# A change to a kernel

A Trainium2 kernel in raw Bass. Each change is traced through the code before it is run; then its result is given, and at the end why.

## The inputs

From the reference program:

~~~python
D_MODEL = 1024
BATCH = 1
SEQ = 512
DEPTH = 1
N_ATTN_HEADS = 8
HEAD_DIM = 64
ATTN_WIDTH = N_ATTN_HEADS * HEAD_DIM
N_CONV_GROUPS = 8
CONV_GROUP_DIM = 64
CONV_WIDTH = N_CONV_GROUPS * CONV_GROUP_DIM
CONV_KSIZE = 3
D_FF = 2816
Q_BLOCK = 128
N_SUBLAYERS = 3
N_MOD = 3
EPS = 1e-6
FFN_RES_WEIGHT = 0.5
MIX_IN_WIDTH = 3 * CONV_WIDTH + 3 * ATTN_WIDTH + 2 * D_MODEL
CHUNK = 64
PLE_DIM = 256
GMLP_GROUPS = 8
GMLP_GROUP_DIM = 128
GMLP_WIDTH = GMLP_GROUPS * GMLP_GROUP_DIM
GMLP_BLOCK = 128
FOX_HEADS = 16
FOX_HEAD_DIM = 64
FOX_WIDTH = FOX_HEADS * FOX_HEAD_DIM
CONV_WIDTH_2 = 3
N_BRANCH = 2
IN_COLS = 2 * GMLP_WIDTH + 3 * FOX_WIDTH + FOX_HEADS + N_BRANCH * D_MODEL
_drawn_inputs = setup_inputs
def setup_inputs(seed=0):
    out = dict(first_inputs(seed))
    for name, value in second_inputs(seed + 1).items():
        if name != "x":
            out[name + "_2"] = value
    return out
def setup_inputs(seed=0):
    import zlib
    import numpy as np
    out = dict(_drawn_inputs(seed))
    spreads = {}
    factors = {'norm1_g': 8.0,
     'norm2_g': 6.278,
     'b_merge': 8.0,
     'norm3_g': 45.82,
     'norm_mix_g_2': 4.313,
     'gmlp_ln_g_2': 8.0,
     'gmlp_ln_b_2': 8.0,
     'norm_ffn_g_2': 12.215,
     'conv_b_2': 12.459,
     'norm_ple_g_2': 200.0,
     'norm_final_g_2': 22.534,
     'gmlp_b_s_2': 3.014,
     'p_2': 8.0,
     'w_ple_2': 8.0,
     'w_ple_gate_2': 8.0}
    for name, (base, spread) in spreads.items():
        noise = np.random.default_rng([zlib.crc32(name.encode()), seed]).standard_normal(out[name].shape)
        drawn = base * np.exp(spread * noise) if base else spread * noise
        out[name] = __import__('jax').numpy.asarray(drawn.astype(out[name].dtype))
    for name, factor in factors.items():
        out[name] = (out[name] * factor).astype(out[name].dtype)
    return out
~~~

## The kernel

This version passes the check below. Parts that the changes do not touch are left out, as marked.

~~~python
from contextlib import ExitStack
import concourse.bass as bass
from concourse import mybir
F32 = mybir.dt.float32
F32R = mybir.dt.float32r
ACT = mybir.ActivationFunctionType
ALU = mybir.AluOpType
AX_X = mybir.AxisListType.X
P = 128
S = 512
D = 1024
DT = D // P
DFF = 2816
FT = DFF // P
ST = S // P
HD = 64
AW = 512
AT = AW // P
# ... lines 19 to 21 left out
RING = 4
LEAD = 3
SLOT = 8 * P
FFN_PARTS = [(0, 12, (6, 6)), (12, 10, (5, 5))]
Q_OFF = {3: 0, 2: 512, 0: 896, 1: 1024}
K_OFF = {0: 0, 1: 512, 3: 896, 2: 1024}
PACK = 1280
T_PARTS = [((0,), 0, 512), ((1, 3), 512, 512), ((2,), 1024, 256)]
B_DENSE, B_S, B_T, B_O = 0, 1, 4, 7
# ... lines 31 to 42 left out
    for _, tiles, _ in FFN_PARTS:
# ... lines 44 to 46 left out
def build(nc, a, out):
    AT_ = plan()
    N_CHUNKS = AT_["end"]
    ctx = ExitStack()
    with ctx:
# ... lines 52 to 65 left out
        uh = place("uh", [P, DT * S], F32R)
        ul = place("ul", [P, DT * S], F32R)
        raw = place("raw", [P, RING * SLOT], F32)
        wh = place("wh", [P, RING * SLOT], F32R)
        wl = place("wl", [P, RING * SLOT], F32R)
        ident = place("ident", [P, P], F32)
# ... lines 72 to 76 left out
        cols = place("cols", [P, 3 * P], F32)
# ... lines 78 to 83 left out
        tmp = place("tmp", [P, 2 * S], F32)
# ... lines 85 to 94 left out
        xtok = place("xtok", [P, ST * D], F32, base_addr + 4 * DT * S)
        vrow = place("vrow", [P, 3 * P], F32, base_addr + 8 * DT * S)
# ... lines 97 to 102 left out
        prod = place("prod", [P, 2 * S], F32, rows(24))
# ... lines 104 to 140 left out
        nbf = place("nbf", [16, 1], F32, rows(13) + 1024)
# ... lines 142 to 156 left out
        ps = ctx.enter_context(nc.psum_tensor("ps", [P, 8 * S], F32))
        def bank(b, c0=0, w=S, p0=0, p1=P):
            return ps[p0:p1, b * S + c0:b * S + c0 + w]
# ... lines 160 to 171 left out
        VROWS = (120, 120, 100)
# ... lines 173 to 176 left out
        w_lo = sem("w_lo")
        chunk_done = sem("chunk_done")
# ... lines 179 to 189 left out
        vec_ld, x_ld = sem("vec_ld"), sem("x_ld")
        wada_ld = [sem(f"wada_ld{k}") for k in range(DT // 2)]
        col_tr, col_ready = sem("col_tr"), sem("col_ready")
# ... lines 193 to 202 left out
        F = Sems("ffn", "pre step gate prod hi lo res")
        ORDER = {"ffn1": 0, "ffn2": 1, "ffn3": 2, "merge1": 0, "merge2": 1}
        A = {"att1": Sems("att1", "q_hi q_lo k_hi k_lo vt v_tr v_hi v_lo f s s_free p t t_hi t_lo av o_hi o_lo na e ln sp c"),
             "att2": Sems("att2", "q_hi q_lo k_hi k_lo vt v_tr v_hi v_lo f f_tr f_tok s s_free nm ri p t t_hi t_lo av o_hi o_lo ncm")}
        CV = Sems("conv1", "c v y hi lo init")
        MG = Sems("merge", "sa sb t1 t2 sum hi lo")
        FG = Sems("fgate", "y ny e ln sp cum hi init done")
        G = Sems("gmlp", "stat aggr sd rinv ld0 ld1 mask0 mask w_tr w_hi w_lo n1 n2 n3 v_hi v_lo mix z bs a a_hi a_lo")
# ... lines 211 to 215 left out
        RES_ROUND = {"ffn1": 1, "out1": 2, "ffn2": 3, "out2": 5, "ffn3": 6}
        FFN_NORM = {"ffn1": 0, "ffn2": 2, "ffn3": 4}
        N_VECS, N_SETUP = 18, 10
# ... lines 219 to 232 left out
        def _(sp):
            def load(c, it, src):
                r, kt = c % RING, src.shape[1]
# ... lines 236 to 262 left out
            def load_merge(name, w_gates, ga0, w_a, w_b):
                nb = AT_[name]
                with sp.Fori(0, DT) as m:
# ... lines 266 to 268 left out
                    load(nb + 3, 4 * m, weight(w_b, 0, w_b.shape[0] // P, m * P))
            def load_square(name, w, col0=0):
                nb = AT_[name]
# ... lines 272 to 277 stand in the diff
                 a["b_merge"][0, 0], a["b_merge"][0, 1], a["c"][0]),
                (a["conv_w_2"][0, 0], a["conv_w_2"][0, 1], a["norm_mix_g_2"][0], a["norm_ffn_g_2"][0],
                 a["norm_ple_g_2"][0], a["final_g"]),
                (a["conv_w_2"][0, 2], a["conv_b_2"][0], a["conv_w"][0, 0], a["conv_w"][0, 1], a["conv_w"][0, 2]),
            )):
                r = 0
                for v in parts:
                    k = v.shape[0] // P
                    sp.dma_start(vrow[r:r + k, t * P:(t + 1) * P], v.rearrange("(r c) -> r c", c=P)).then_inc(vec_ld, 16)
                    r += k
# ... lines 288 to 295 stand in the diff
            wm = a["w_mix_in"][0]
            load_attention("att1", 4, wm, 3 * AW, 4 * AW, 5 * AW, 0)
            nb = AT_["conv1"]
            with sp.Fori(0, AT // 2) as i:
# ... lines 300 to 305 left out
            load(AT_["fgate"], 0, weight(wi, 0, DT, 5 * D))
            load_attention("att2", 8, wi, 2 * D, 3 * D, 4 * D, D)
            nb = AT_["zu"]
# ... lines 309 to 315 left out
            with sp.Fori(0, DT // 2) as i:
                for s in range(4):
                    w, kt = (a["w_ple_gate_2"][0], DT) if s % 2 == 0 else (a["w_ple_2"][0], 2)
                    load(nb + s, 4 * i, weight(w, 0, kt, 256 * i + (s // 2) * P))
            for b in range(ST):
                sp.wait_ge(FN["y"], 2 * b + 2)
                sp.dma_start(out[0, b * P:(b + 1) * P, :], yout[:, b * D:(b + 1) * D]).then_inc(out_done, 16)
            sp.wait_ge(out_done, 16 * ST)
        @block.tensor
        def _(pe):
            def mm3(dst, lh, ll, rh, rl, first, last):
                pe.matmul(dst, lh, rh, start=first, stop=False, skip_group_check=True)
                pe.matmul(dst, lh, rl, start=False, stop=False, skip_group_check=True)
                return pe.matmul(dst, ll, rh, start=False, stop=last, skip_group_check=True)
            def dense(c, it, b, kt, xh, xl, k0=0, first=True, last=True, ready=None):
                r = c % RING
                pe.wait_ge(w_lo, RING + c + 1 + it)
                for k in range(kt):
                    if ready is not None:
                        pe.wait_ge(ready[0], ready[1] + k + 1)
                    w = slice(r * SLOT + k * P, r * SLOT + (k + 1) * P)
# ... lines 337 to 342 stand in the diff
                pe.wait_ge(ssq_add, 9 * q + 10)
                pe.matmul(bank(B_O), mean_w[:, :], ssq[:, :], start=True, stop=True).then_inc(ms_done, 1)
# ... lines 345 to 357 stand in the diff
                        pe.wait_ge(s_["res"], 2 + r0 + DT)
                    with pe.Fori(0, DT // 2) as i:
                        for mm in range(2):
                            if part == 0:
                                pe.wait_ge(s_["res"], r0 + mm + 1 + 2 * i)
                            else:
                                pe.wait_ge(h_new, 8 * q + mm + 1 + 2 * i)
                            for x in range(2):
                                k0 = x * kts[0]
                                dense(db + 2 * mm + x, 4 * i, 4 + mm, kts[x], ah, al, k0, x == 0, x == 1,
                                      (s_["lo"], 2 + n0 + j0 + k0) if mm == 0 else None)
# ... lines 369 to 376 left out
            def scores(t, A_, g, hh, kind):
                for i in (3, 2, 0, 1):
# ... lines 379 to 385 left out
                    mm = pe.matmul(bank(B_S, Q_OFF[i] + i * P, P), ident_r[:, :], mask[:, :], start=False, stop=True,
                                   skip_group_check=True)
                mm.then_inc(A_["s"], 1)
            def turn_probs(t, A_, hh):
                for x, (keys, _, _) in enumerate(T_PARTS):
                    for j in keys:
                        for i in range(j, ST):
                            mm = pe.transpose(bank(B_T, K_OFF[j] + (i - j) * P, P),
                                              t["pr"][:, hh * PACK + Q_OFF[i] + j * P:hh * PACK + Q_OFF[i] + (j + 1) * P],
                                              ident[:, :])
                    mm.then_inc(A_["t"], 1)
            def values(t, A_, p, hh):
                for x, (keys, _, _) in enumerate(T_PARTS):
                    pe.wait_ge(A_["t_lo"], 6 * p + (3 * hh + x + 1))
                    for j in keys:
                        v = slice(hh * 512 + j * P, hh * 512 + (j + 1) * P)
                        c = slice(K_OFF[j], K_OFF[j] + (ST - j) * P)
                        mm = mm3(bank(B_O, j * P, (ST - j) * P), t["vh"][:, v], t["vl"][:, v], t["pth"][:, c], t["ptl"][:, c],
                                 hh == 0 and j == 0, hh == 1 and x == 2)
                mm.then_inc(A_["av"], 1)
            def attention(name, t, kind, pairs, norm):
                A_, nb = A[name], AT_[name]
                def head_scores(p, hh):
                    if hh == 0:
                        pe.wait_ge(A_["q_lo"], p + 1)
                        pe.wait_ge(A_["k_lo"], p + 1)
                    pe.wait_ge(A_["s_free"], 2 * p + (hh + 1))
                    if kind == 2:
                        pe.wait_ge(A_["ncm"], 2 * p + (hh + 1))
                    scores(t, A_, p, hh, kind)
# ... lines 416 to 427 stand in the diff
                    pe.wait_ge(A_["v_lo"], p + 1)
                    pe.wait_ge(A_["f"], p + 1)
                    turn_probs(t, A_, 0)
                    if not last:
                        dense(nb + 4, 4 * p, B_DENSE, DT, uh, ul)
                    pe.wait_ge(A_["o_lo"], p + 1)
                    values(t, A_, p, 0)
                    if not last:
                        pe.wait_ge(A_["q_lo"], p + 2)
                        dense(nb + 5, 4 * p, B_DENSE, DT, uh, ul)
                    pe.wait_ge(A_["p"], 2 * p + 3)
                    turn_probs(t, A_, 1)
                    if not last:
                        head_scores(p + 1, 0)
                    values(t, A_, p, 1)
                    if kind == 2:
# ... lines 444 to 463 stand in the diff
                nb, q, n0 = AT_[name], RES_ROUND[name], DT * ORDER["merge" + name[-1]]
                with pe.Fori(0, DT // 4) as i:
                    for s in range(4):
                        pe.wait_ge(h_new, 8 * q + s - 1 + 4 * i)
                        dense(nb + s, 4 * i, 4 + s, DT, xh, xl, ready=(MG["lo"], n0 + 1) if s == 0 else None)
# ... lines 469 to 478 stand in the diff
                    pe.wait_ge(h_new, 2 + m - 3)
# ... lines 480 to 485 stand in the diff
            for v in range(2):
                for m in range(DT):
                    mm = pe.matmul(bank(6, v * DT + m, 1), ada_acc[:, v * D + m * P:v * D + (m + 1) * P],
                                   one_col[:, :], start=True, stop=True, skip_group_check=True)
            mm.then_inc(ada_red, 1)
# ... lines 491 to 495 left out
            nb = AT_["conv1"]
            with pe.Fori(0, AT // 2) as i:
                for s in range(4):
                    pe.wait_ge(CV["c"] if s % 2 == 0 else CV["v"], s // 2 + 1 + 2 * i)
                    dense(nb + s, 4 * i, s, DT, uh, ul)
            merge("merge1", (y1h, y1l), (o1h, o1l), AT, (CV["lo"], AT), (A["att1"]["o_lo"], 1 + 4))
            pe.wait_ge(mods_done, 4)
            ada_reduce(3)
            pe.wait_ge(mods_done, 5)
            project("out1", m1h, m1l)
            mean_square(2)
# ... lines 507 to 514 stand in the diff
            with pe.Fori(0, DT // 4) as i:
                for s in range(4):
                    m = 4 * i + s
                    pe.wait_ge(G["mask"], m + 1)
                    pe.wait_ge(G["w_lo"], m + 1)
                    pe.transpose(bank(4 + s % 2, 0, P), gsm[:, (s % 2) * 4 * P:(s % 2) * 4 * P + P], ident[:, :]).then_inc(G["w_tr"], 1)
                    pe.wait_ge(G["z"], m + 1)
                    dense(nb + s, 4 * i, s % 2, DT, uh, ul)
                    pe.wait_ge(G["w_lo"], m + 3)
                    pe.wait_ge(G["v_lo"], m + 2)
                    pe.wait_ge(G["bs"], m + 1)
                    for b in range(ST):
                        v = slice(b * P, (b + 1) * P)
                        w = slice((s % 2) * P, (s % 2 + 1) * P)
                        mm = mm3(bank(2 + s % 2, b * P, P), gvh[:, v], gvl[:, v], gwh[:, w], gwl[:, w], True, True)
                    mm.then_inc(G["mix"], 1)
            merge("merge2", (gah, gal), (o2h, o2l), DT, (G["a_lo"], DT + 1), (A["att2"]["o_lo"], 1 + 8))
            project("out2", m2h, m2l)
            mean_square(5)
            ffn("ffn3", True)
            mean_square(6)
            pe.wait_ge(PL["ld"], 16)
            for m in range(2):
                for b in range(ST):
                    mm = pe.transpose(bank(4 + m, b * P, P), ptok[:, b * 256 + m * P:b * 256 + (m + 1) * P], ident[:, :])
                mm.then_inc(PL["tr"], 1)
            nb = AT_["ple"]
            pe.wait_ge(PL["lo"], 2)
            with pe.Fori(0, DT // 2) as i:
                for mm_ in range(2):
                    pe.wait_ge(PL["sg"], mm_ + 1 + 2 * i)
                    dense(nb + 2 * mm_, 4 * i, 2 * mm_, DT, uh, ul, ready=u_at(5) if mm_ == 0 else None)
# ... lines 547 to 549 left out
            for b in range(ST):
                for m in range(DT):
                    mm = pe.transpose(bank(2 * b + m // 4, (m % 4) * P, P), h[:, m * S + b * P:m * S + (b + 1) * P], ident[:, :])
                mm.then_inc(FN["tr"], 1)
        @block.scalar
        def _(act):
            def split(c, it):
                r = c % RING
                w = slice(r * SLOT, (r + 1) * SLOT)
                act.wait_ge(raw_ld[r], 16 * (c // RING + 1) + 4 * it)
                act.wait_ge(chunk_done, c + 1 + it)
                act.activation(wh[:, w], raw[:, w], ACT.Copy).then_inc(w_hi, 1)
            def done(c, it):
                act.wait_ge(chunk_done, RING + c + 1 + it)
            def square_tile(q, m, r):
                act.wait_ge(h_new, m + (8 * q + 3))
                act.wait_ge(ssq_add, m + (9 * q + 1))
                act.activation(sq[:, r * S:(r + 1) * S], tile(h, m), ACT.Square).then_inc(sq_done, 1)
            def root(q):
# ... lines 569 to 575 stand in the diff
                        act.wait_ge(norm_t, 8 * k + r + 1 + 2 * i)
                        src = tmp[:, r * S:(r + 1) * S]
                        if shift is None:
                            act.activation(tile(uh, m), src, ACT.Copy).then_inc(norm_hi, 1)
                        else:
                            act.activation(tile(uh, m), src, ACT.Identity, bias=mods[:, bass.ds(2 * i + (shift + r), 1)]).then_inc(norm_hi, 1)
            def ffn(f, conv):
                s_, q, n0, r0 = F, RES_ROUND[f], FT * ORDER[f], DT * ORDER[f]
                for part, ((j0, tiles, kts), (gb, db)) in enumerate(zip(FFN_PARTS, chunks[f])):
                    if not conv:
# ... lines 586 to 588 left out
                    with act.Fori(0, tiles // 2) as i:
                        for r in range(2):
# ... lines 591 to 594 left out
                            if conv:
                                act.wait_ge(s_["prod"], 1 + n0 + j)
                                act.activation(tmp[:, buf], bank(2 * r), ACT.Identity, bias=cols[:, bass.ds(2 * i + (C_CB + j0 + r), 1)],
                                               scale=cols[:, bass.ds(2 * i + (C_CW2 + j0 + r), 1)]).then_inc(s_["pre"], 1)
                                split(c + 1 + LEAD, 4 * i)
                                done(c + 1, 4 * i)
                                act.activation(sq[:, buf], bank(2 * r + 1), ACT.Identity, bias=cols[:, bass.ds(2 * i + (C_CB + FT + j0 + r), 1)],
                                               scale=cols[:, bass.ds(2 * i + (C_CW2 + FT + j0 + r), 1)]).then_inc(s_["pre"], 1)
                                act.wait_ge(s_["step"], 4 * j + 10)
                                act.activation(tmp[:, buf], tmp[:, buf], ACT.Gelu_apprx_tanh).then_inc(s_["pre"], 1)
                            else:
                                act.wait_ge(s_["prod"], 1 + n0 + j)
                                act.activation(sq[:, buf], bank(2 * r), ACT.Silu).then_inc(s_["gate"], 1)
                                split(c + 1 + LEAD, 4 * i)
                            act.wait_ge(s_["prod"], 3 + n0 + j)
                            act.activation(tile(ah, 2 * i + r), prod[:, buf], ACT.Copy).then_inc(s_["hi"], 1)
                    with act.Fori(0, DT // 2) as i:
                        for r in range(2):
                            for x in range(2):
                                split(db + 2 * r + x + LEAD, 4 * i)
                            if part == 1:
                                square_tile(q, 2 * i + r, r)
            def attention(name, t, kind, pairs):
                A_, nb = A[name], AT_[name]
                def q_hi(c, it, p):
# ... lines 620 to 628 stand in the diff
                    act.wait_ge(A_["p"], 2 * p + (hh + 1))
                    act.activation(x0, bank(B_S, 0, PACK), ACT.Abs).then_inc(A_["na"], 1)
                    act.wait_ge(A_["na"], 2 * p + (hh + 1))
# ... lines 632 to 634 left out
                def probabilities(p, hh):
                    pr = hh * PACK
                    if kind == 1:
# ... lines 638 to 647 left out
                def turned_hi(p, hh):
                    act.wait_ge(A_["av"], 2 * p + (hh + 1))
                    for x, (_, c0, w) in enumerate(T_PARTS):
                        act.wait_ge(A_["t"], 6 * p + (3 * hh + x + 1))
                        act.activation(t["pth"][:, c0:c0 + w], bank(B_T, c0, w), ACT.Copy).then_inc(A_["t_hi"], 1)
                def body(p, last):
                    c, it = nb + 2, 4 * p
# ... lines 655 to 665 left out
                    if kind == 1:
                        act.activation(tile(cb1, p), bank(B_T + 2), ACT.Copy).then_inc(A_["f"], 1)
                    else:
                        act.activation(tmp[:, 0:S], bank(B_T + 2), ACT.Gelu_apprx_tanh).then_inc(A_["f"], 1)
# ... lines 670 to 679 left out
                    if not last:
                        split(c + 2 + LEAD, it)
                        q_hi(c + 2, it, p + 1)
                    if kind == 1:
                        probabilities(p, 1)
                    if not last:
                        split(c + 3 + LEAD, it)
                        k_hi(c + 3, it)
                    turned_hi(p, 1)
                    act.wait_ge(A_["av"], 2 * p + 3)
                    act.activation(tile(t["oh"], p), bank(B_O), ACT.Copy).then_inc(A_["o_hi"], 1)
                act.wait_ge(zeroed, 6 * kind)
# ... lines 692 to 698 stand in the diff
                    body(p, False)
                body(pairs - 1, True)
            def merge(name, mh, bias):
                s_, nb, n0 = MG, AT_[name], DT * ORDER[name]
                act.preload_act_table(ACT.Sigmoid)
                with act.Fori(0, DT) as m:
                    for s, (sg, used) in enumerate(((s_["sa"], s_["t1"]), (s_["sb"], s_["t2"]))):
                        split(nb + s + LEAD, 4 * m)
                        done(nb + s, 4 * m)
                        act.wait_ge(used, m + (n0 + 1))
                        kw = {} if bias is None else {"bias": cols[:, bass.ds(m + (bias + DT * s), 1)]}
                        act.activation(tmp[:, s * S:(s + 1) * S], bank(s), ACT.Sigmoid, **kw).then_inc(sg, 1)
                    split(nb + 2 + LEAD, 4 * m)
                    split(nb + 3 + LEAD, 4 * m)
                    act.wait_ge(s_["sum"], m + (n0 + 1))
                    act.activation(tile(mh, m), sq[:, 0:S], ACT.Copy).then_inc(s_["hi"], 1)
            def project(name):
                nb, q = AT_[name], RES_ROUND[name]
                with act.Fori(0, DT // 4) as i:
                    for s in range(4):
                        split(nb + s + LEAD, 4 * i)
                        square_tile(q, 4 * i + s, s % 2)
            for sm, n in CREDITS_ACT:
                act.sem_inc(sm, n)
# ... lines 723 to 734 stand in the diff
            attention("att1", t1, 1, 4)
            nb = AT_["conv1"]
            with act.Fori(0, AT // 2) as i:
                for r in range(2):
                    split(nb + 2 * r + LEAD, 4 * i)
                    done(nb + 2 * r, 4 * i)
                    act.wait_ge(CV["v"], 2 * i + (r + 1))
                    act.activation(sq[:, r * S:(r + 1) * S], bank(2 * r), ACT.Copy).then_inc(CV["c"], 1)
                    split(nb + 2 * r + 1 + LEAD, 4 * i)
                    act.wait_ge(CV["y"], 8 * i + (4 * r + 4))
                    act.activation(tile(y1h, 2 * i + r), ycv[:, r * S:(r + 1) * S], ACT.Copy).then_inc(CV["hi"], 1)
# ... lines 746 to 756 left out
            act.wait_ge(FG["y"], 1)
            act.activation(sq[0:16, 0:S], tmp[0:16, 0:S], ACT.Abs).then_inc(FG["ny"], 1)
            act.wait_ge(FG["ny"], 1)
# ... lines 760 to 816 left out
        def _(dve):
            def split(c, it):
                r = c % RING
                w = slice(r * SLOT, (r + 1) * SLOT)
                dve.wait_ge(w_hi, c + 1 + it)
                dve.tensor_tensor(wl[:, w], raw[:, w], wh[:, w].bitcast(F32), ALU.subtract).then_inc(w_lo, 1)
            def done(c, it):
                dve.wait_ge(chunk_done, RING + c + 1 + it)
            def clear_sum(q):
                dve.memset(ssq[:, :], 0.0).then_inc(ssq_add, 1)
            def add_square(q, m, r):
                dve.wait_ge(sq_done, m + (8 * q + 1))
                dve.wait_ge(ssq_add, m + (9 * q + 2))
                dve.tensor_tensor(ssq[:, :], ssq[:, :], sq[:, r * S:(r + 1) * S], ALU.add).then_inc(ssq_add, 1)
            def inverse(q):
                dve.wait_ge(rms_done, q + 1)
# ... lines 833 to 839 stand in the diff
                        g = gain[0][:, bass.ds(2 * i + (gain[1] + r), 1)]
                        dve.scalar_tensor_tensor(tmp[:, r * S:(r + 1) * S], tile(h, 2 * i + r), g, inv[:, :],
                                                 ALU.mult, ALU.mult).then_inc(norm_t, 1)
                    for r in range(2):
                        m = 2 * i + r
                        dve.wait_ge(norm_hi, 8 * k + r + 1 + 2 * i)
                        src = tmp[:, r * S:(r + 1) * S]
                        if shift is None:
                            dve.tensor_tensor(tile(ul, m), src, tile(uh, m).bitcast(F32), ALU.subtract).then_inc(u_ready, 1)
                        else:
                            dve.scalar_tensor_tensor(tile(ul, m), src, mods[:, bass.ds(2 * i + (shift + r), 1)],
                                                     tile(uh, m).bitcast(F32), ALU.add, ALU.subtract).then_inc(u_ready, 1)
            def modulation(n, v0, count):
                dve.wait_ge(ada_red, n)
                dve.tensor_tensor(mods[:, v0 * DT:(v0 + count) * DT], bank(6, 0, count * DT),
                                  cols[:, C_BADA + v0 * DT:C_BADA + (v0 + count) * DT], ALU.add).then_inc(mods_done, 1)
                dve.wait_ge(mods_done, n)
            def gain_of(l, c_norm, n):
                v = (3 * l + 1) * DT
                dve.scalar_tensor_tensor(gains[:, l * DT:(l + 1) * DT], mods[:, v:v + DT], 1.0, cols[:, c_norm:c_norm + DT],
                                         ALU.add, ALU.mult).then_inc(derived, 1)
# ... lines 861 to 877 left out
            def ffn(f, conv, gate):
                s_, q, n0, r0 = F, RES_ROUND[f], FT * ORDER[f], DT * ORDER[f]
                for part, ((j0, tiles, kts), (gb, db)) in enumerate(zip(FFN_PARTS, chunks[f])):
                    with dve.Fori(0, tiles // 2) as i:
                        for r in range(2):
# ... lines 883 to 905 left out
                            dve.tensor_tensor(prod[:, buf], factors[0], factors[1], ALU.mult).then_inc(s_["prod"], 1)
# ... lines 907 to 909 left out
                            dve.tensor_tensor(tile(al, 2 * i + r), prod[:, buf], tile(ah, 2 * i + r).bitcast(F32),
                                              ALU.subtract).then_inc(s_["lo"], 1)
# ... lines 912 to 920 left out
                    with dve.Fori(0, DT // 2) as i:
                        for r in range(2):
# ... lines 923 to 925 left out
                            residual(2 * i + r, 4 + r, gate, s_["res"] if part == 0 else h_new)
                            if part == 1:
                                add_square(q, 2 * i + r, r)
            def attention(name, t, kind, pairs):
                A_, nb = A[name], AT_[name]
                def q_lo(p):
                    dve.wait_ge(A_["q_hi"], p + 1)
                    for hh, (p0, p1) in enumerate(((0, HD), (HD, P))):
                        c_ = slice(hh * S, (hh + 1) * S)
# ... lines 935 to 943 stand in the diff
                def maxima(p, hh, last):
                    if kind == 1:
                        return
                    dve.wait_ge(A_["s"], 2 * p + (hh + 1))
                    for i in range(ST):
                        x = dve.tensor_reduce(small[:, M_NM + 4 * hh + i:M_NM + 4 * hh + i + 1], bank(B_S, Q_OFF[i], (i + 1) * P),
                                              AX_X, ALU.max, negate=True)
                    x.then_inc(A_["nm"], 1)
                    if not last:
                        forget_row(p, hh)
                def weights(p, hh):
                    g1 = 2 * p + (hh + 1)
                    if kind == 1:
                        x0, x1, z = t["x"][:, 0:PACK], t["x"][:, PACK:2 * PACK], bank(B_S, 0, PACK)
                        dve.wait_ge(A_["ln"], g1)
                        dve.scalar_tensor_tensor(x0, z, 0.0, x0, ALU.max, ALU.add).then_inc(A_["sp"], 1)
                        dve.wait_ge(A_["sp"], g1)
# ... lines 961 to 965 left out
                        dve.tensor_tensor(x0, z, x1, ALU.subtract).then_inc(A_["s_free"], 1)
                    else:
# ... lines 968 to 971 left out
                        for i in range(ST):
                            c = t["pr"][:, hh * PACK + Q_OFF[i]:hh * PACK + Q_OFF[i] + (i + 1) * P]
                            x = dve.tensor_scalar(c, c, small[:, ri.start + i:ri.start + i + 1], None, ALU.mult)
                        x.then_inc(A_["p"], 1)
                def turned_lo(p, hh):
                    for x, (_, c0, w) in enumerate(T_PARTS):
                        dve.wait_ge(A_["t_hi"], 6 * p + (3 * hh + x + 1))
                        dve.tensor_tensor(t["ptl"][:, c0:c0 + w], bank(B_T, c0, w), t["pth"][:, c0:c0 + w].bitcast(F32),
                                          ALU.subtract).then_inc(A_["t_lo"], 1)
                def body(p, last):
                    c, it = nb + 2, 4 * p
                    maxima(p, 0, last)
# ... lines 984 to 994 stand in the diff
                    if not last:
                        split(c + 2 + LEAD, it)
                        q_lo(p + 1)
                    if kind == 1:
                        weights(p, 1)
                    if not last:
                        split(c + 3 + LEAD, it)
                        k_lo(p + 1)
                    turned_lo(p, 1)
                    dve.wait_ge(A_["o_hi"], p + 1)
                    dve.tensor_tensor(tile(t["ol"], p), bank(B_O), tile(t["oh"], p).bitcast(F32), ALU.subtract).then_inc(A_["o_lo"], 1)
                    if kind == 2:
                        dve.wait_ge(A_["f_tr"], p + 1)
                        for b in range(ST):
                            st = bnst[:, b * 48 + p * 6:b * 48 + p * 6 + 6] if isinstance(p, int) else bnst[:, bass.ds(p * 6 + b * 48, 6)]
                            dve.bn_stats(st, bank(B_T, b * P, P)).then_inc(G["stat"], 1)
                        for b in range(ST):
                            v = vtok[:, b * D + p * P:b * D + (p + 1) * P] if isinstance(p, int) else vtok[:, bass.ds(p * P + b * D, P)]
                            x = dve.tensor_copy(v, bank(B_T, b * P, P))
                        x.then_inc(A_["f_tok"], 1)
# ... lines 1015 to 1021 stand in the diff
            def merge(name, ml):
                s_, nb, n0 = MG, AT_[name], DT * ORDER[name]
                with dve.Fori(0, DT) as m:
# ... lines 1025 to 1027 left out
                    for x, (gate, out_) in enumerate(((s_["sa"], s_["t1"]), (s_["sb"], s_["t2"]))):
                        if x == 1:
                            split(nb + 3 + LEAD, 4 * m)
                        dve.wait_ge(gate, m + (n0 + 2))
                        done(nb + 2 + x, 4 * m)
                        dve.wait_ge(s_["lo"], m + (n0 + 1))
                        dve.tensor_tensor(sq[:, x * S:(x + 1) * S], tmp[:, x * S:(x + 1) * S], bank(2 + x), ALU.mult).then_inc(out_, 1)
                    dve.wait_ge(s_["t2"], m + (n0 + 2))
                    dve.tensor_tensor(sq[:, 0:S], sq[:, 0:S], sq[:, S:2 * S], ALU.add).then_inc(s_["sum"], 1)
                    dve.wait_ge(s_["hi"], m + (n0 + 1))
                    dve.tensor_tensor(tile(ml, m), sq[:, 0:S], tile(mh_of[name], m).bitcast(F32), ALU.subtract).then_inc(s_["lo"], 1)
            def project(name, gate):
                nb, q = AT_[name], RES_ROUND[name]
                clear_sum(q)
                with dve.Fori(0, DT // 4) as i:
                    for s in range(4):
                        split(nb + s + LEAD, 4 * i)
                        done(nb + s, 4 * i)
                        residual(4 * i + s, 4 + s, gate, h_new)
                        add_square(q, 4 * i + s, s % 2)
            mh_of = {"merge1": m1h, "merge2": m2h}
# ... lines 1049 to 1067 stand in the diff
                for v in range(2):
                    acc = ada_acc[:, v * D:(v + 1) * D]
                    w = wada[:, (2 * k + v) * D:(2 * k + v + 1) * D]
                    if k == 0:
                        dve.tensor_scalar(acc, w, cact[:, 0:1], None, ALU.mult).then_inc(ada0, 1)
                    else:
                        dve.wait_ge(ada0, 2 * k + v - 1)
                        dve.scalar_tensor_tensor(acc, w, cact[:, k:k + 1], acc, ALU.mult, ALU.add).then_inc(ada0, 1)
# ... lines 1076 to 1086 left out
            for r in range(2):
                dve.memset(vcv[:, r * (S + 2):r * (S + 2) + 2], 0.0).then_inc(CV["init"], 1)
            dve.wait_ge(CV["init"], 2)
            nb = AT_["conv1"]
            with dve.Fori(0, AT // 2) as i:
                for r in range(2):
# ... lines 1093 to 1098 left out
                    dve.wait_ge(CV["v"], 2 * i + (r + 3))
                    kw = [cols[:, bass.ds(2 * i + (C_KW + x * AT + r), 1)] for x in range(3)]
                    dve.tensor_scalar(y, vcv[:, v0:v0 + S], kw[0], None, ALU.mult).then_inc(CV["y"], 1)
                    for x in (1, 2):
                        dve.wait_ge(CV["y"], 8 * i + (4 * r + x))
                        dve.scalar_tensor_tensor(y, vcv[:, v0 + x:v0 + x + S], kw[x], y, ALU.mult, ALU.add).then_inc(CV["y"], 1)
                    dve.wait_ge(CV["y"], 8 * i + (4 * r + 3))
                    dve.tensor_tensor(y, y, tile(cb1, 2 * i + r), ALU.mult).then_inc(CV["y"], 1)
                    dve.wait_ge(CV["hi"], 2 * i + (r + 1))
                    dve.tensor_tensor(tile(y1l, 2 * i + r), y, tile(y1h, 2 * i + r).bitcast(F32), ALU.subtract).then_inc(CV["lo"], 1)
# ... lines 1109 to 1112 left out
            norm(2, 2, (gains, 2 * DT), 6 * DT)
            ffn("ffn2", False, (small, M_G2))
            inverse(3)
            clear_sum(4)
            for k in range(DT):
                dve.scalar_tensor_tensor(h[:, k * S:(k + 1) * S], h[:, k * S:(k + 1) * S], cols[:, C_FIN + k:C_FIN + k + 1],
                                         inv[:, :], ALU.mult, ALU.mult).then_inc(h_new, 1)
            for k in range(DT):
                add_square(4, k, k % 2)
            norm(4, 3, (cols, C_NMIX), None)
            split(AT_["fgate"] + LEAD, 0)
# ... lines 1124 to 1130 stand in the diff
            dve.tensor_tensor_scan(sq[0:16, S:2 * S], sq[0:16, 0:S], sq[0:16, 0:S], 0.0, ALU.add, ALU.max).then_inc(FG["cum"], 1)
            dve.wait_ge(FG["hi"], 1)
            dve.tensor_tensor(ncum[32:48, :], sq[0:16, S:2 * S], ncum[0:16, :].bitcast(F32), ALU.subtract).then_inc(FG["done"], 1)
            dve.memset(onehot[:, :], 0.0).then_inc(FG["done"], 1)
            dve.wait_ge(FG["done"], 3)
            dve.tensor_copy(onehot[0:16, :], ident[0:16, 0:16]).then_inc(FG["done"], 1)
            dve.tensor_copy(onehot[32:48, :], ident[32:48, 32:48]).then_inc(FG["done"], 1)
            dve.wait_ge(FG["done"], 5)
            for hh in range(2):
                dve.tensor_scalar(ncm[hh][:, :], ncum[:, :].bitcast(F32), onehot[0:64, hh:hh + 1], None, ALU.mult).then_inc(A["att2"]["ncm"], 1)
# ... lines 1141 to 1149 left out
            with dve.Fori(0, DT // 4) as i:
                for s in range(4):
                    m = 4 * i + s
                    sm = [gsm[:, (s % 2) * 4 * P + x * P:(s % 2) * 4 * P + (x + 1) * P] for x in range(4)]
# ... lines 1154 to 1168 left out
                    dve.tensor_tensor(gwl[:, w], bank(4 + s % 2, 0, P), gwh[:, w].bitcast(F32), ALU.subtract).then_inc(G["w_lo"], 1)
# ... lines 1170 to 1216 left out
        def _(pool):
# ... lines 1218 to 1264 left out
            pool.dma_start(nbf[:, :], a["b_f_2"][0].rearrange("(h o) -> h o", o=1)).then_inc(FG["init"], 16)
# ... lines 1266 to 1268 left out
            def load_group(m, slot):
# ... lines 1270 to 1273 left out
                for x, v in enumerate((a["gmlp_ln_g_2"], a["gmlp_ln_b_2"])):
                    pool.dma_start(d[:, (1 + x) * P:(2 + x) * P], v[0:1, bass.ds(m * P, P)].partition_broadcast(P)).then_inc(ld, 16)
                pool.dma_start(d[:, 3 * P:4 * P], a["gmlp_b_s_2"][0, g1, :].partition_broadcast(P)).then_inc(ld, 16)
            def mask_group(i, slot):
                w = gsm[:, slot * 4 * P:slot * 4 * P + P]
                pool.wait_ge(G["ld0"] if slot == 0 else G["ld1"], 64 * i + 64)
                pool.tensor_tensor(w, w, gmask[:, :], ALU.mult).then_inc(G["mask"], 1)
            pool.wait_ge(A["att2"]["t"], 6 * 8)
# ... lines 1282 to 1295 stand in the diff
            pool.dma_start(fgb[:, :], a["norm_final_g_2"].rearrange("(o n) -> o n", o=1).partition_broadcast(P)).then_inc(FN["ld"], 16)
_INS = ["x", "c", "w_ada", "b_ada", "norm1_g", "ffn1_w_gu", "ffn1_w_down", "norm2_g", "w_mix_in", "b_merge", "conv_w",
        "w_conv_out", "w_attn_out", "w_out", "norm3_g", "ffn2_w_gu", "ffn2_w_down", "final_g", "p_2", "norm_mix_g_2",
# ... lines 1299 to 1315 left out
~~~

## The check

Each version is built for the chip and then run in the instruction-level simulator with its race detector on. The run must end, and the outputs must be finite and agree with the reference within bounds. A version can fail by a data race, a semaphore race, a deadlock, NaN or inf, wrong values, a read of memory that it has not written, or a refusal by the build. The simulator fills memory that was never written with NaN and refuses most reads of bytes that still belong to an earlier tile.

## Change 1, to the kernel above

~~~diff
--- before.py
+++ after.py
@@ -272,6 +272,8 @@
                 with sp.Fori(0, DT // 4) as i:
                     for s in range(4):
                         load(nb + s, 4 * i, weight(w, 0, DT, 512 * i + (col0 + s * P)))
+            sp.dma_start(xtok[:, :].rearrange("p (b n) -> p b n", b=ST),
+                         a["x"][0].rearrange("(b p) n -> p b n", p=P)).then_inc(x_ld, 16)
             n = 0
             for t, parts in enumerate((
                 (a["b_ada"][0], a["norm1_g"][0], a["norm2_g"][0], a["norm3_g"][0],
@@ -288,8 +290,6 @@
                     n += 1
                 assert r == VROWS[t]
             assert n == N_VECS
-            sp.dma_start(xtok[:, :].rearrange("p (b n) -> p b n", b=ST),
-                         a["x"][0].rearrange("(b p) n -> p b n", p=P)).then_inc(x_ld, 16)
             for k in range(DT):
                 sp.dma_start(wada[:, k * 2 * D:(k + 1) * 2 * D], a["w_ada"][0, k * P:(k + 1) * P, 0:2 * D]).then_inc(wada_ld[k // 2], 16)
             load_ffn("ffn1", a["ffn1_w_gu"][0], a["ffn1_w_down"][0])
@@ -337,6 +337,17 @@
                     x = slice((k0 + k) * S, (k0 + k + 1) * S)
                     mm = mm3(bank(b), wh[:, w], wl[:, w], xh[:, x], xl[:, x], first and k == 0, last and k == kt - 1)
                 mm.then_inc(chunk_done, 1)
+            def dense_pair(c, banks, kt, xh, xl, ready):
+                pe.wait_ge(w_lo, RING + c + 2)
+                for k in range(kt):
+                    pe.wait_ge(ready[0], ready[1] + k + 1)
+                    x = slice(k * S, (k + 1) * S)
+                    for n, b in enumerate(banks):
+                        r = (c + n) % RING
+                        w = slice(r * SLOT + k * P, r * SLOT + (k + 1) * P)
+                        mm = mm3(bank(b), wh[:, w], wl[:, w], xh[:, x], xl[:, x], k == 0, k == kt - 1)
+                        if k == kt - 1:
+                            mm.then_inc(chunk_done, 1)
             def u_at(norm):
                 return (u_ready, 2 + 8 * norm)
             def mean_square(q):
@@ -345,13 +356,19 @@
             def ffn(f, conv):
                 s_, q, n0, r0 = F, RES_ROUND[f], FT * ORDER[f], DT * ORDER[f]
                 for part, ((j0, tiles, kts), (gb, db)) in enumerate(zip(FFN_PARTS, chunks[f])):
-                    with pe.Fori(0, tiles // 2) as i:
+                    def up(i, s):
+                        if conv:
+                            pe.wait_ge(s_["step"], 4 * (j0 + s // 2) + 2 * (s % 2) + 2 + 8 * i)
+                        else:
+                            pe.wait_ge(s_["gate"] if s % 2 == 0 else s_["prod"], n0 + j0 + s // 2 + 1 + 2 * i)
+                        dense(gb + s, 4 * i, s, DT, uh, ul)
+                    if part == 0:
+                        dense_pair(gb, (0, 1), DT, uh, ul, u_at(FFN_NORM[f]))
+                        up(0, 2)
+                        up(0, 3)
+                    with pe.Fori(1 - part, tiles // 2) as i:
                         for s in range(4):
-                            if conv:
-                                pe.wait_ge(s_["step"], 4 * (j0 + s // 2) + 2 * (s % 2) + 2 + 8 * i)
-                            else:
-                                pe.wait_ge(s_["gate"] if s % 2 == 0 else s_["prod"], n0 + j0 + s // 2 + 1 + 2 * i)
-                            dense(gb + s, 4 * i, s, DT, uh, ul, ready=u_at(FFN_NORM[f]) if s == 0 and part == 0 else None)
+                            up(i, s)
                     if f == "ffn1":
                         ada_reduce(part)
                     if part == 1:
@@ -416,12 +433,14 @@
                 def body(p, last):
                     pe.wait_ge(A_["k_lo"], p + 1)
                     dense(nb + 2, 4 * p, B_DENSE, DT, uh, ul)
+                    if kind == 2:
+                        pe.wait_ge(FG["y"], 1)
                     dense(nb + 3, 4 * p, B_T + 2, DT, uh, ul)
-                    head_scores(p, 1)
                     pe.wait_ge(A_["vt"], p + 1)
                     for j in range(ST):
                         mm = pe.transpose(bank(B_T + 1, j * P, P), sq[:, j * P:(j + 1) * P], ident[:, :])
                     mm.then_inc(A_["v_tr"], 1)
+                    head_scores(p, 1)
                     pe.wait_ge(A_["p"], 2 * p + 2)
                     if kind == 2:
                         pe.wait_ge(A_["f_tok"], p + 1)
@@ -444,20 +463,22 @@
                         for j in range(ST):
                             mm = pe.transpose(bank(B_T, j * P, P), tmp[:, j * P:(j + 1) * P], ident[:, :])
                         mm.then_inc(A_["f_tr"], 1)
-                dense(nb, 0, B_DENSE, DT, uh, ul, ready=u_at(norm))
-                pe.wait_ge(A_["q_lo"], 1)
-                dense(nb + 1, 0, B_DENSE, DT, uh, ul)
+                if kind == 1:
+                    dense_pair(nb, (B_DENSE, B_T), DT, uh, ul, u_at(norm))
+                else:
+                    dense_pair(nb - 1, (B_T + 2, B_DENSE), DT, uh, ul, u_at(norm))
+                    dense(nb + 1, 0, B_T, DT, uh, ul)
                 head_scores(0, 0)
                 with pe.Fori(0, pairs - 1) as p:
                     body(p, False)
                 body(pairs - 1, True)
             def merge(name, xa, xb, kt, ready_a, ready_b):
                 s_, nb, n0 = MG, AT_[name], DT * ORDER[name]
-                for sm, v in (ready_a, ready_b):
-                    pe.wait_ge(sm, v)
                 with pe.Fori(0, DT) as m:
                     for s, free in enumerate((s_["sa"], s_["sb"], s_["t1"], s_["t2"])):
                         pe.wait_ge(free, m + (n0 + 1))
+                        if s >= 2:
+                            pe.wait_ge(*(ready_a if s == 2 else ready_b))
                         x, k = ((uh, ul), DT) if s < 2 else (xa if s == 2 else xb, kt)
                         dense(nb + s, 4 * m, s, k, x[0], x[1])
             def project(name, xh, xl):
@@ -469,10 +490,6 @@
             for sm, n in CREDITS_PE:
                 pe.sem_inc(sm, n)
             pe.wait_ge(setup, N_SETUP)
-            pe.wait_ge(vec_ld, 16 * N_VECS)
-            for t, n in enumerate(VROWS):
-                mm = pe.transpose(bank(7, t * P, n), vrow[0:n, t * P:(t + 1) * P], ident[0:n, 0:n])
-            mm.then_inc(col_tr, 1)
             pe.wait_ge(x_ld, 16)
             for m in range(DT):
                 if m >= 4:
@@ -480,6 +497,10 @@
                 for b in range(ST):
                     mm = pe.transpose(bank(m % 4, b * P, P), xtok[:, b * D + m * P:b * D + (m + 1) * P], ident[:, :])
                 mm.then_inc(x_tr, 1)
+            pe.wait_ge(vec_ld, 16 * N_VECS)
+            for t, n in enumerate(VROWS):
+                mm = pe.transpose(bank(7, t * P, n), vrow[0:n, t * P:(t + 1) * P], ident[0:n, 0:n])
+            mm.then_inc(col_tr, 1)
             pe.wait_ge(col_ready, 1)
             mean_square(0)
             pe.wait_ge(ada0, 16)
@@ -507,8 +528,6 @@
             ffn("ffn2", False)
             mean_square(3)
             mean_square(4)
-            dense(AT_["fgate"], 0, B_DENSE, DT, uh, ul, ready=u_at(3))
-            pe.wait_ge(FG["y"], 1)
             attention("att2", t2, 2, 8, 3)
             nb = AT_["zu"]
             pe.wait_ge(A["att2"]["f_tok"], 1 + 8)
@@ -569,7 +588,8 @@
                 act.wait_ge(ms_done, q + 1)
                 act.activation(rt[:, :], bank(B_O), ACT.Sqrt, bias=eps_col[:, 0:1]).then_inc(rms_done, 1)
             def norm(q, k, shift):
-                root(q)
+                if q > 0:
+                    root(q)
                 with act.Fori(0, DT // 2) as i:
                     for r in range(2):
                         m = 2 * i + r
@@ -620,9 +640,9 @@
                     done(c, it)
                     act.activation(t["qh"][0:HD, 0:S], bank(B_DENSE, 0, S, 0, HD), ACT.Copy, scale=Q_SCALE)
                     act.activation(t["qh"][HD:P, S:2 * S], bank(B_DENSE, 0, S, HD, P), ACT.Copy, scale=Q_SCALE).then_inc(A_["q_hi"], 1)
-                def k_hi(c, it):
+                def k_hi(c, it, b=B_DENSE):
                     done(c, it)
-                    act.activation(t["kh"][:, :], bank(B_DENSE), ACT.Copy).then_inc(A_["k_hi"], 1)
+                    act.activation(t["kh"][:, :], bank(b), ACT.Copy).then_inc(A_["k_hi"], 1)
                 def log_terms(p, hh):
                     x0 = t["x"][:, 0:PACK]
                     act.wait_ge(A_["s"], 2 * p + (hh + 1))
@@ -692,7 +712,7 @@
                 split(nb + LEAD, 0)
                 q_hi(nb, 0, 0)
                 split(nb + 1 + LEAD, 0)
-                k_hi(nb + 1, 0)
+                k_hi(nb + 1, 0, B_T)
                 if kind == 1:
                     act.preload_act_table_set("natural_log_exp_and_others")
                 with act.Fori(0, pairs - 1) as p:
@@ -723,12 +743,13 @@
             act.preload_act_table(ACT.Silu)
             act.wait_ge(col_ready, 1)
             act.activation(cact[:, :], cols[:, C_C:C_C + DT], ACT.Silu).then_inc(c_act, 1)
-            for c in range(LEAD):
-                split(c, 0)
             act.wait_ge(setup, N_SETUP)
             with act.Fori(0, DT // 2) as i:
                 for r in range(2):
                     square_tile(0, 2 * i + r, r)
+            root(0)
+            for c in range(LEAD):
+                split(c, 0)
             norm(0, 0, 0)
             ffn("ffn1", False)
             norm(1, 1, 3 * DT)
@@ -833,7 +854,8 @@
                 dve.reciprocal(inv[:, :], rt[:, :]).then_inc(inv_done, 1)
                 dve.wait_ge(inv_done, q + 1)
             def norm(q, k, gain, shift):
-                inverse(q)
+                if q > 0:
+                    inverse(q)
                 with dve.Fori(0, DT // 2) as i:
                     for r in range(2):
                         dve.wait_ge(u_ready, 8 * k + r + 1 + 2 * i)
@@ -935,9 +957,9 @@
                         x = dve.scalar_tensor_tensor(t["ql"][p0:p1, c_], bank(B_DENSE, 0, S, p0, p1), Q_SCALE,
                                                      t["qh"][p0:p1, c_].bitcast(F32), ALU.mult, ALU.subtract)
                     x.then_inc(A_["q_lo"], 1)
-                def k_lo(p):
+                def k_lo(p, b=B_DENSE):
                     dve.wait_ge(A_["k_hi"], p + 1)
-                    dve.tensor_tensor(t["kl"][:, :], bank(B_DENSE), t["kh"][:, :].bitcast(F32), ALU.subtract).then_inc(A_["k_lo"], 1)
+                    dve.tensor_tensor(t["kl"][:, :], bank(b), t["kh"][:, :].bitcast(F32), ALU.subtract).then_inc(A_["k_lo"], 1)
                 def forget_row(p, hh):
                     o = onehot[0:64, hh:hh + 1] if isinstance(p, int) else onehot[0:64, bass.ds(2 * p + (2 + hh), 1)]
                     dve.tensor_scalar(ncm[hh][:, :], ncum[:, :].bitcast(F32), o, None, ALU.mult).then_inc(A_["ncm"], 1)
@@ -984,11 +1006,11 @@
                     split(c + LEAD, it)
                     weights(p, 0)
                     split(c + 1 + LEAD, it)
-                    maxima(p, 1, last)
                     dve.wait_ge(A_["v_hi"], p + 1)
                     for hh in range(2):
                         x = dve.tensor_tensor(v_head(t["vl"], hh), v_bank(hh), v_head(t["vh"], hh).bitcast(F32), ALU.subtract)
                     x.then_inc(A_["v_lo"], 1)
+                    maxima(p, 1, last)
                     if kind == 2:
                         weights(p, 1)
                     turned_lo(p, 0)
@@ -1015,7 +1037,7 @@
                 split(nb + LEAD, 0)
                 q_lo(0)
                 split(nb + 1 + LEAD, 0)
-                k_lo(0)
+                k_lo(0, B_T)
                 with dve.Fori(0, pairs - 1) as p:
                     body(p, False)
                 body(pairs - 1, True)
@@ -1049,19 +1071,20 @@
             for sm, n in CREDITS_DVE:
                 dve.sem_inc(sm, n)
             clear_sum(0)
-            dve.wait_ge(col_tr, 1)
-            for t, n in enumerate(VROWS):
-                x = dve.tensor_copy(cols[:, t * P:t * P + n], bank(7, t * P, n))
-            x.then_inc(col_ready, 1)
             dve.wait_ge(setup, N_SETUP)
             for x, (d_, s0) in enumerate(((ident_r, ident[:, :]), (ones_r, ones_f), (neg_strict, sneg), (neg_causal, cneg))):
                 dve.tensor_copy(d_[:, :], s0).then_inc(setup_r, 1)
             for m in range(DT):
                 dve.wait_ge(x_tr, m + 1)
                 dve.tensor_copy(h[:, m * S:(m + 1) * S], bank(m % 4)).then_inc(h_new, 1)
+            dve.wait_ge(col_tr, 1)
+            for t, n in enumerate(VROWS):
+                x = dve.tensor_copy(cols[:, t * P:t * P + n], bank(7, t * P, n))
+            x.then_inc(col_ready, 1)
             with dve.Fori(0, DT // 2) as i:
                 for r in range(2):
                     add_square(0, 2 * i + r, r)
+            inverse(0)
             dve.wait_ge(c_act, 1)
             for k in range(DT):
                 dve.wait_ge(wada_ld[k // 2], 32)
@@ -1124,7 +1147,7 @@
             dve.memset(ncum[:, :].bitcast(F32), 0.0).then_inc(FG["done"], 1)
             dve.wait_ge(FG["init"], 16)
             done(AT_["fgate"], 0)
-            dve.tensor_scalar(tmp[0:16, 0:S], bank(B_DENSE, 0, S, 0, 16), nbf[:, 0:1], -1.0, ALU.add, ALU.mult).then_inc(FG["y"], 1)
+            dve.tensor_scalar(tmp[0:16, 0:S], bank(B_T + 2, 0, S, 0, 16), nbf[:, 0:1], -1.0, ALU.add, ALU.mult).then_inc(FG["y"], 1)
             dve.wait_ge(FG["ln"], 1)
             dve.scalar_tensor_tensor(sq[0:16, 0:S], tmp[0:16, 0:S], 0.0, sq[0:16, 0:S], ALU.max, ALU.add).then_inc(FG["sp"], 1)
             dve.wait_ge(FG["sp"], 1)
@@ -1282,14 +1305,14 @@
             load_group(0, 0)
             load_group(1, 1)
             pool.wait_ge(G["mask0"], 2)
+            mask_group(0, 0)
             with pool.Fori(0, DT // 2 - 1) as i:
                 for r in range(2):
-                    mask_group(i, r)
+                    mask_group(i + r, 1 - r)
                     pool.wait_ge(setup, 1)
                     pool.wait_ge(G["bs"], 2 * i + (r + 3))
                     load_group(2 * i + (r + 2), r)
-            for r in range(2):
-                mask_group(DT // 2 - 1, r)
+            mask_group(DT // 2 - 1, 1)
             pool.wait_ge(h_new, 2 + 8 * 7)
             pool.dma_start(ptok[:, :].rearrange("p (b n) -> p b n", b=ST),
                            a["p_2"][0, 0].rearrange("(b p) n -> p b n", p=P)).then_inc(PL["ld"], 16)
~~~

### Trace

1. Hunks in order.
 - SP: the `xtok` load moves ahead of the `vrow` loads (`x_ld`, `vec_ld`).
 - PE: new `dense_pair`, two banks fed per k, over `w_lo`, `ready` and `chunk_done`.
 - PE ffn: `up`; trip 0 of part 0 becomes a pair on banks 0 and 1; the `Fori` starts at 1.
 - PE attention body: wait on `FG["y"]`; `head_scores(p, 1)` goes after the v transposes (bank 5).
 - PE attention head: q/k pair in banks 0 and 4; for kind 2 the forget chunk goes to bank 6, q to 0, k to 4.
 - PE merge: the `ready_a`/`ready_b` waits move to s = 2 and s = 3.
 - PE start: x transposes before column transposes (banks 0-3, bank 7).
 - PE: separate fgate dense and its wait removed.
 - ACT/DVE: `root(0)`/`inverse(0)` moved earlier; `k_hi`/`k_lo` take a bank; DVE `maxima(p, 1)` after `v_lo`; column copies after the h copies; the FG read comes from bank 6.
 - Pool: masking runs one group ahead.

2. Start-up: can the new order block? PE waits `x_ld`, transposes into banks 0-3, and from m = 4 waits on `h_new`. DVE now waits `setup`, then copies h, so `h_new` rises. PE then does the columns in bank 7, DVE copies them, and `col_ready` releases PE and ACT. `mean_square(0)` writes bank 7 (`B_O`) only after `pe.wait_ge(col_ready, 1)`, so the copy is finished.

 ACT squares, DVE adds up to `ssq_add` 10, PE incs `ms_done`, ACT `root(0)`, DVE `inverse(0)`, then the ada loop PE awaits at `ada0` 16. There is no cycle. The three early splits on ACT wait only on raw loads and credits. `if q > 0` skips just `norm(0, ...)`, whose root and inverse now stand earlier. What `xtok` and `vrow` overlay is left out; each is still read before `ms_done`.

3. `dense_pair(gb, (0, 1), ...)`: are both weights split? Every phase does `split(c + LEAD)` with LEAD = 3 as it handles chunk c, so gb, gb+1 and gb+2 are split before this phase starts. The wait `RING + c + 2` covers gb+1. `chunk_done` is incremented once per bank at k = 7, bank 0 first, each on the last matmul reading its ring slot.

 The dropped `gate`/`prod`/`step` waits guarded banks 0 and 1. The first matmul still waits `u_ready` of this norm, and that DVE norm follows the previous residuals, so earlier readers of these banks are behind it. Trip 0 then runs up(0,2) and up(0,3) with old waits; trips 1..5 use it = 4..20; part 1 starts at 0. Counts agree.

4. Attention 1 head: q to bank 0, k to bank 4. ACT `k_hi(nb + 1, 0, B_T)` and DVE `k_lo(0, B_T)` read bank 4. `head_scores` waits `q_lo` and `k_lo`; scores fill banks 1-3. Bank 4 is next written by `turn_probs`, after `k_lo`. This holds.

5. Attention 2 head: does nb - 1 equal the fgate chunk? `plan` is left out; SP loads fgate immediately before att2, which fits. The wait is for chunk nb, split during ffn2. DVE reads bank 6 rows 0-15 after `done(AT_["fgate"], 0)` and incs `FG["y"]`. Bank 6 is next written by `dense(nb + 3, ..., B_T + 2)`, straight after `pe.wait_ge(FG["y"], 1)`. PE needs nothing more from FG until `ncm`, which `head_scores` awaits.

6. Body swap. PE: v, f, wait `vt`, v transposes, then scores for head 1. DVE: wait `v_hi`, `v_lo`, then `maxima(p, 1)`. For kind 2 this would block if ACT ran `probabilities(p, 1)`, which needs `nm`, before `v_hi`. ACT's order there is left out (670-679). DVE's printed sequence of v, then `weights(p, 1)`, then `turned_lo` suggests no cycle. Nothing printed shows one, so no fault is charged here.

7. Pool: mask(0,0). i=0, r=0: mask(0,1), load 2 into slot 0. r=1: mask(1,0) waits ld0 128, supplied by load 2; load 3 into slot 1. i=1, r=0: mask(1,1) waits ld1 128. i=2, r=1: mask(3,0) after load 6. Last: mask(3,1) after load 7. Groups come out 0..7 in order, and each slot reload still waits `bs`. No fault.

8. Merge 1: chunks s = 0, 1 start without `ready_a`. At m = 0 `sa` ≥ 1 is met by a credit. Is conv finished with banks 0 and 1? Let conv chunks be 0..7, merge 8 and 9. ACT's copy of bank 0 (chunk 4) stands before its `split(nb + 2*r + 1 + LEAD)` = split 8, so `w_hi` and then `w_lo` for chunk 8 follow the copy; ACT is strict FIFO, as the Trainium skill's TensorE page says. Chunk 9 is split while handling chunk 6, after DVE's r = 0 work on bank 1, which produced the `v` that printed code consumes. Banks 2 and 3 keep `ready_a`. So merge 1 is covered.

9. Merge 2: the same question after the gmlp loop. `dense(nb + s, 4 * i, s % 2, ...)` puts m = 6 in bank 0 and m = 7 in bank 1. Reuse is guarded by `pe.wait_ge(G["z"], m + 1)`: with two buffers and first wait 1 already met, the wait at m = 7 stands for z(5). After dense(7) PE waits `w_lo` 10, `v_lo` 9 and `bs` 8, which is group 5's `bs` by the same two-slot count; it does the mix matmuls and enters merge 2.

 s = 0: `sa` ≥ 0 + 8 + 1 = 9, already met by merge 1's eight plus the credit; `w_lo` for zu+8, split at m = 5. Bank 0 needs z(6), which `v_lo` of group 7 plausibly follows.

 s = 1: `sb` ≥ 9, met likewise; `w_lo` for zu+9, split at m = 6. Then bank 1 is overwritten with `start=True`.

10. What orders that write after the reader of z(7)? Not `G["z"]`, which PE never awaits for m = 7. Not the splits, finished in iteration 6. `v_lo`(7) and `w_lo`(7) concern gating weights and normalised v, not bank 1. Before the change, `G["a_lo"]` ≥ DT + 1 = 9 stood ahead of the loop and implied a(7), hence z(7). It now stands only at s = 2.

 The order could survive only if the z(7) read precedes `v_hi`(7) or `v_lo`(7) on its engine; those lines (760-816, 1170-1216) are left out. The skill's PSUM page says the hardware neither arbitrates nor stalls a PE write against an engine's read of one bank, so a semaphore is required.

11. Weighing. Start-up, ffn, both attention heads and the Pool loop close. An access with no printed ordering is merge 2's write of bank 1 against the last z read, after its covering `a_lo` wait was moved. Forecast: a data race on PSUM there, with real doubt because the reader's place is unseen.

Verdict before the run: it fails with a data race (chance of passing: 42 in 100).

### Result

The version failed with a data race.

~~~text
PsumBankConflict: PSUM bank conflict (core 0): PE WRITE(ps) and the earlier Activation READ(ps) both use PSUM bank 1, partitions 0-31, and nothing orders them: the earlier instruction is Activation instruction #758 and engine PE is only synchronized with Activation instructions through #757.
Prior Instruction I-6352 : ACT Activation wait:S[gmlp_a]>=R[Activation_tmp_6307] out=[dt.float32@tmp_68_set+512:[[1024, 128], [1, 512]]] in=[dt.float32@ps_set+512:[[4096, 128], [1, 512]], 0, 1, 0] func=ActivationFunctionType.Gelu_apprx_tanh  update:S[gmlp_z]++1
Current Instruction I-4001 :  PE Matmult wait:S[w_lo]>=R[PE_tmp_3998] out=[dt.float32@ps_set+512:[[4096, 128], [1, 512]]] in=[dt.float32r@uh_50_set:[[4096, 128], [1, 512]], dt.float32r@wh_53_set+2048:[[4096, 128], [1, 128]]] start_tensor_calc=True stop_tensor_calc=False tile_size=(128, 128) tile_position=(0, 0) 
~~~

## Trying a fix

Steps 9 and 10 already found this fault. The PE Matmult into `ps_set+512`, bank 1, is merge 2's chunk s = 1; the earlier reader, Activation #758 (`update:S[gmlp_z]++1`), is z(7), while PE is synchronized only through #757. A repair must put `a_lo` ≥ DT + 1 before that chunk.

~~~diff
--- before.py
+++ after.py
@@ -478,6 +478,6 @@
                     for s, free in enumerate((s_["sa"], s_["sb"], s_["t1"], s_["t2"])):
                         pe.wait_ge(free, m + (n0 + 1))
-                        if s >= 2:
-                            pe.wait_ge(*(ready_a if s == 2 else ready_b))
+                        if s >= 2 or (s == 1 and name == "merge2"):
+                            pe.wait_ge(*(ready_b if s == 3 else ready_a))
                         x, k = ((uh, ul), DT) if s < 2 else (xa if s == 2 else xb, kt)
                         dense(nb + s, 4 * m, s, k, x[0], x[1])
~~~

The wait for `a_lo` 9 gated all of merge 2 before the change, so it can be reached and stands behind z(7). Chunk s = 0 still starts early; its bank 0 write was not reported, and merge 1 keeps its order. The remaining risk is a fault this stop hid: an early sigmoid of s = 0 into `tmp` against a gmlp reader in a left-out line, or something in `ffn3`. ACT's own order likely covers the former. Chance of passing: 86 in 100.

The patched version passed the check.

The run confirms that ordering merge 2's s = 1 behind `a_lo` 9 clears the report; the patched version was not run on a chip. It cures the fault with more order than needed: s = 1 now also waits for the last `a_lo` increment, which is more than the read of bank 1; s = 0 keeps its early start. "must put `a_lo` ≥ DT + 1" is too strong, since a `z` count reaching the last Gelu would do. That `a_lo` 9 stands behind z(7) rests on left-out lines.

## Why change 1 failed

The rule is in the Trainium skill's PSUM page: a TensorE write and a ScalarE read on one bank and quadrant at the same time collide, and the read returns wrong data, with no arbitration. Before the change, the `pe.wait_ge(sm, v)` on `(G["a_lo"], DT + 1)` ahead of the loop protected both gate chunks. A chip would be exposed too; not run.

The trace in hindsight. Steps 9 and 10 decided it, and their finding holds. The "only" in step 10 is too narrow: PE also waits `w_lo` 10 after dense(7), so a z(7) read placed before `w_hi`(7) on its engine would have been ordered as well. Recounted: `sa` and `sb` 9, `w_lo` 10, `v_lo` 9, `bs` 8 and the Pool's masks 0 to 7 all agree with the printed lines; the splits of merge 2's chunks 8 and 9 at m = 5 and 6 are inferred from LEAD, since those lines are left out.

Step 6 rested on left-out ACT lines; steps 9 and 10 rested on the unseen place of the Gelu and of the splits, with "plausibly follows" for bank 0 a guess. The result settles step 10's doubt: nothing unseen ordered bank 1. The patched version adds no wait before s = 0 and passed, which agrees with the guess for bank 0 without showing which line orders it. The trace charged no second fault, and the run of the patched version showed none.

To carry over. When a wait is moved later inside a loop so that early iterations start sooner, list every bank or buffer that those iterations now write, on any engine they release, and check that some remaining order reaches the previous phase's last reader. With two-buffer credits, the earlier loop's own wait stops two groups short.
